# A change to a kernel

A Trainium2 kernel in raw Bass. Each change is traced through the code before it is run; then its result is given, and at the end why.

## The inputs

From the reference program:

~~~python
D_MODEL = 1024
BATCH = 1
SEQ = 512
DEPTH = 1
M_HEADS = 4
M_V_DIM = 128
M_QK_DIM = 64
M_CHUNK = 64
A_HEADS = 8
A_HEAD_DIM = 64
WINDOWS = (128, 512, 2048)
DILATIONS = (1, 4, 16)
ROT_DIM = A_HEAD_DIM // 4
ROPE_THETA = 500000.0
MIX_WIDTH = M_HEADS * M_V_DIM + A_HEADS * A_HEAD_DIM
IN_SPLITS = (M_HEADS * M_QK_DIM, M_HEADS * M_QK_DIM, M_HEADS * M_V_DIM, M_HEADS * M_V_DIM,
             4 * M_HEADS, A_HEADS * A_HEAD_DIM, A_HEADS * A_HEAD_DIM, A_HEADS * A_HEAD_DIM)
IN_COLS = sum(IN_SPLITS)
D_FF = 2816
N_MOD = 9
HALF_STEP = 0.5
EPS = 1e-6
NEG_INF = -1e30
DEPTH_2 = 2
RMS_EPS = 1e-6
LN_EPS = 1e-5
MIX_WIDTH_2 = D_MODEL
POOL_WIDTH = MIX_WIDTH_2 // 2
POOL_WINDOWS = (2, 4, 8, 16)
POOL_GROUPS = len(POOL_WINDOWS)
POOL_GROUP_DIM = POOL_WIDTH // POOL_GROUPS
SSM_WIDTH = MIX_WIDTH_2 - POOL_WIDTH
SSM_GROUP_DIM = 16
SSM_GROUPS = SSM_WIDTH // SSM_GROUP_DIM
SSM_STATE = 64
DT_MIN = 0.001
DT_MAX = 0.1
CONV_CHANNELS = D_MODEL
CONV_KERNEL = 31
def setup_inputs(seed=0):
    out = dict(first_inputs(seed))
    for name, value in second_inputs(seed + 1).items():
        if name != "x":
            out[name + "_2"] = value
    return out
def setup_inputs(seed=0):
    import zlib
    import numpy as np
    out = dict(_drawn_inputs(seed))
    spreads = {}
    factors = {'g_ffn1': 8.0,
     'g_mix': 7.428,
     'g_q': 8.0,
     'g_k': 8.0,
     'g_mh': 64.0,
     'g_ffn2': 8.0,
     'pool_scale_2': 3.244,
     'ssm_log_dt_2': 19.77,
     'ssm_a_re_2': 64.0,
     'ssm_a_im_2': 19.319,
     'ssm_b_re_2': 30.32,
     'ssm_b_im_2': 29.632,
     'ssm_c_re_2': 30.032,
     'ssm_c_im_2': 30.176,
     'conv_b_2': 4.371,
     'conv_ln_g_2': 2.742,
     'conv_ln_b_2': 8.0}
    for name, (base, spread) in spreads.items():
        noise = np.random.default_rng([zlib.crc32(name.encode()), seed]).standard_normal(out[name].shape)
        drawn = base * np.exp(spread * noise) if base else spread * noise
        out[name] = __import__('jax').numpy.asarray(drawn.astype(out[name].dtype))
    for name, factor in factors.items():
        out[name] = (out[name] * factor).astype(out[name].dtype)
    return out
~~~

## The kernel

This version passes the check below. Parts that the changes do not touch are left out, as marked.

~~~python
from contextlib import ExitStack
import numpy as np
import concourse.bass as bass
from concourse import mybir
F32 = mybir.dt.float32
F32R = mybir.dt.float32r
ALU = mybir.AluOpType
ACT = mybir.ActivationFunctionType
P = 128
S = 512
D = 1024
KT = D // P
# ... lines 13 to 29 left out
N_FIN, N_EVEN, N_ODD, N_LAST = 3, 4, 5, 6
# ... lines 31 to 41 left out
TURN = [6.28125, 0.0019350051879882812, 3.019916050561733e-07]
EVEN_IN = 16
S5_LOADS = 6 + 2 * 8 + 4
HALVES = [slice(0, 64), slice(64, 128)]
EVEN_TILES = [4, 5, 6, 7, 8, 0, 9, 1, 10, 2, 11, 3, 12, 13, 14, 15]
MAT = 8
SEC = 3
GLU_TILES = [0, 2, 1, 3]
# ... lines 50 to 56 stand in the diff
MH, AH, DH = 4, 8, 64
IN_TILES = ([("gates", 0, 1536)] + [("mq", t, t * P) for t in range(2)] + [("mk", t, 256 + t * P) for t in range(2)]
            + [("mv", t, 512 + t * P) for t in range(4)] + [("mo", t, 1024 + t * P) for t in range(4)]
            + [("aq", t, 1552 + t * P) for t in range(4)] + [("ak", t, 2064 + t * P) for t in range(4)]
            + [("av", t, 2576 + t * P) for t in range(4)])
FIRST, LATER = 13, 12
MSTEPS = 4 * MH
PER_STEP = LATER * KT // MSTEPS
# ... lines 65 to 78 left out
def constants():
# ... lines 80 to 82 left out
    ln_count = np.where(count > 0, np.log(np.maximum(count, 1)), -1e30).astype(f)
# ... lines 84 to 97 left out
    for h in range(MH):
# ... lines 99 to 101 left out
    return {"pool_edge": np.ascontiguousarray(np.broadcast_to(edge, (P, 4, 16))), "ident": np.eye(P, dtype=f), "ln_count": ln_count, "causal": causal,
            "rope_cos": np.tile(cos, (2, 1)), "rope_sin": np.tile(sin, (2, 1)),
            "swap": swap, "head_ones": heads, "pick": pick}
def upto(eng, sem, value):
    if isinstance(value, int) and value <= 0:
        return
    eng.wait_ge(sem, value)
def rounds(eng, first, last, body, peel=False):
    if peel:
        body(first)
        first += 1
    if first < last:
        with eng.Fori(first, last) as i:
# ... lines 115 to 119 left out
def build_program(nc, a, out):
    ctx = ExitStack()
    with ctx:
# ... lines 123 to 130 left out
        def sem(name):
            return ctx.enter_context(nc.semaphore(name))
# ... lines 133 to 172 left out
        vm = put("vm", [P, ST, MH, P + 1])
        va = put("va", [P, ST, S])
        mo = put("mo", [P, MH, S])
# ... lines 176 to 190 left out
        z_g = mo[0:GR, 0]
        li_g = mo[0:GR, 1]
        e_g = mo[0:GR, 2]
        lf_g = mo[0:GR, 3]
# ... lines 195 to 197 left out
        put = region(at_of["a_hi"], 2 * MH * S * 4)
        bm = put("bm", [P, 4, S])
        e_m = put("e_m", [P, 4, S])
        put = region(at_of["a_lo"], 2 * MH * S * 4)
        hm = put("hm", [P, MH, ST, P])
        dg = put("dg", [P, 2, 2, ST, P])
        put = region(at_of["a_hi"] + 2 * MH * S * 4, 2 * S * 4)
        ln_count = put("ln_count", [P, 7 * P])
        nm_d = nc.dram_tensor("nm_d", [GR, S], F32).ap()
        head_sq = mx[:, 1, 0:4 * MH]
# ... lines 208 to 245 left out
        pv = put("pv", [P, 2, 16 + S])
# ... lines 247 to 254 left out
        gb = put("gb", [P, 2, TAPS - 1 + S])
        pacc = put("pacc", [P, 2, S])
        cw = put("cw", [P, KT, TAPS])
        tap_of = [tmp2[:, 0], tmp2[:, 1], sq[:, 0], sq[:, 1]]
        cw_rows = put("cw_rows", [TAPS, D])
# ... lines 260 to 263 left out
        dgc = put("dgc", [P, sum(PE_TAPS), P])
        put = region(at_of["a_hi"] + KT * S * 4, 3 * S * 4)
        lsq = put("lsq", [P, 2, S])
        m0n = put("m0n", [P, S])
# ... lines 268 to 275 left out
        ps = [ctx.enter_context(nc.psum_tensor(f"ps{i}", [P, S], F32)) for i in range(8)]
        w_loaded = [sem(f"w_loaded{i}") for i in range(RING)]
        w_hi_ready = sem("w_hi_ready")
        w_split = sem("w_split")
        w_used = sem("w_used")
        const_in, x_in, zeroed = sem("const_in"), sem("x_in"), sem("zeroed")
        cols_t, cols_ready = sem("cols_t"), sem("cols_ready")
        x_t, x_ready, silu_c = sem("x_t"), sem("x_ready"), sem("silu_c")
        ada_in = [sem(f"ada_in{i}") for i in range(KT)]
        ada_done, ada_sum, mod_ready = sem("ada_done"), sem("ada_sum"), sem("mod_ready")
        sq_ready, sq_used, ln_ready, rs_ready = sem("sq_ready"), sem("sq_used"), sem("ln_ready"), sem("rs_ready")
# ... lines 287 to 292 stand in the diff
        mix_const = sem("mix_const")
        proj_read = sem("proj_read")
        g16_ready = sem("g16_ready")
        picked, g_chain = sem("picked"), sem("g_chain")
        lsig = sem("lsig")
        g_t, gcol_ready = sem("g_t"), sem("gcol_ready")
# ... lines 299 to 318 stand in the diff
                                                         sem("yt_ready"), sem("yp_done"))
        y_ready, pw_self, win_ready = sem("y_ready"), sem("pw_self"), sem("win_ready")
# ... lines 321 to 327 stand in the diff
        out_done = sem("out_done")
        cq_ready, var_sum, lr_ready = sem("cq_ready"), sem("var_sum"), sem("lr_ready")
        cn_ready, cs_ready, yo_ready, fin_ready = sem("cn_ready"), sem("cs_ready"), sem("yo_ready"), sem("fin_ready")
        out_t, out_copied, out_stored = sem("out_t"), [sem("out_copied0"), sem("out_copied1")], sem("out_stored")
        block = ctx.enter_context(nc.Block())
        def sublayer(sub):
            return gs[:, sub * KT:(sub + 1) * KT], mod[:, 3 * sub * KT:(3 * sub + 1) * KT]
        w_gu = [a["w_gu1"][0], a["w_gu2"][0]]
# ... lines 336 to 411 left out
        def _(pool):
# ... lines 413 to 428 left out
            for tile, name in ((swap, "swap"), (head_ones, "head_ones")):
                pool.dma_start(tile[:], a[name]).then_inc(mix_const, 16)
            pool.wait_ge(w_used, T_MIX)
            for tile, name in ((pick, "pick"), (causal, "causal"), (rope_cos, "rope_cos"),
                               (rope_sin, "rope_sin")):
                pool.dma_start(tile[:], a[name]).then_inc(mix_const, 16)
            pool.wait_ge(g_chain, 10)
            pool.dma_start(nm_d, neg_m[:]).then_inc(nm_stored, 16)
            pool.wait_ge(nm_stored, 16)
            for d in range(4):
                upto(pool, e_ready, 8 * (d - 1))
                for r in range(2):
# ... lines 441 to 447 stand in the diff
                pool.wait_ge(s5_rows, 1)
                for r in range(2):
                    half = slice(r * DH, (r + 1) * DH)
                    pool.dma_start(s_rows[0:16, half], by_half(a["ssm_a_re_2"][0])[r]).then_inc(s5_in, 16)
                    pool.dma_start(s_rows[32:48, half], by_half(a["ssm_a_im_2"][0])[r]).then_inc(s5_in, 16)
                    pool.dma_start(s_ldt[64:80, r:r + 1], by_half(a["ssm_log_dt_2"][0].unsqueeze(1))[r]).then_inc(s5_in, 16)
                for ri, name in enumerate(("re", "im")):
                    for r in range(2):
# ... lines 456 to 506 left out
                def by_powers(col, first, out_, minus):
                    full = [P, 4, L, SH]
                    p_r, p_i = (pw[:, r, first:first + L, 4 * t:4 * t + 4].rearrange("p d q -> p q d").unsqueeze(3)
# ... lines 510 to 571 left out
            def even_mixer():
# ... lines 573 to 579 left out
                def windows(g):
                    pool.wait_ge(even_read, 6 + 2 * g)
                    upto(pool, pd_ready, g)
                    src = pv[:, g % 2]
# ... lines 584 to 593 left out
                for t in range(2):
                    load_mats(t, 1)
                pool.dma_start(pool_w[:], a["pool_w_2"][0].rearrange("g c d -> c g d")).then_inc(pool_in, 16)
                pool.dma_start(edge[:], a["pool_edge"]).then_inc(pool_in, 16)
                pool.memset(xs[:, :, :, :, 0:1], 0.0)
                for kt in range(1, KT - 1):
                    pool.wait_ge(sq_ready, squares(N_EVEN, kt))
                    upto(pool, even_added, kt - 1)
# ... lines 602 to 609 stand in the diff
                        pool.wait_ge(v_ready, g + 1)
                        load_mats(2 + g, 0)
                    else:
                        pool.wait_ge(yc_done, g - 1)
                        load_mats(g, 1)
                    windows(g)
            def odd_mixer():
# ... lines 617 to 623 stand in the diff
                        upto(pool, pool_tap, m)
                        pool.wait_ge(tap_prod, m + 1)
                        pool.tensor_tensor(pacc[:, t % 2], pacc[:, t % 2], tap_of[m % 4], ALU.add).then_inc(pool_tap, 1)
            set_up()
            even_mixer()
            odd_mixer()
        @block.scalar
        def _(act):
            act.wait_ge(cols_ready, 1)
            act.activation(cs[:], cols[:, C_C:C_C + KT], ACT.Silu).then_inc(silu_c, 1)
            def hi(i, c):
                act.wait_ge(w_loaded[c % RING], i * 16 + (c // RING + 1) * 16)
                upto(act, w_used, i * RING + (c - RING + 1))
                act.activation(w_hi[:, c % RING], w_in[:, c % RING], ACT.Copy).then_inc(w_hi_ready, 1)
# ... lines 638 to 647 left out
            def two_squares(kt):
# ... lines 649 to 655 left out
                act.activation(tmp[:, 0] if kt == 0 else ring[:, 1], xT[:, kt], ACT.Square,
                               scale=cols[:, G_FINAL + kt:G_FINAL + kt + 1]).then_inc(sq_ready, 1)
            def scaled_hi(kt, g):
                act.activation(h_hi[:, kt], xT[:, kt], ACT.Copy, scale=g[:, kt:kt + 1]).then_inc(h_hi_ready, 1)
            def norm_rs(n):
# ... lines 661 to 665 left out
                act.activation(rs[:], ps[3 if n == N_ODD else 0][:], ACT.Ln, bias=eps[:], scale=1.0 / D).then_inc(ln_ready, 1)
                act.wait_ge(ln_ready, n + 1)
                act.activation(rs[:], rs[:], ACT.Exp, scale=-0.5).then_inc(rs_ready, 1)
            def final_and_even_rs():
                act.wait_ge(sq_used, SUMMED[N_FIN])
                act.activation(tmp2[:, 0], ps[0][:], ACT.Ln, bias=eps[:], scale=1.0 / D).then_inc(ln_ready, 1)
                act.wait_ge(ln_ready, N_FIN + 1)
                act.activation(tmp2[:, 1], tmp2[:, 0], ACT.Exp, scale=-1.0).then_inc(fin_chain, 1)
                act.wait_ge(fin_chain, 1)
                act.activation(tmp2[:, 0], tmp2[:, 0], ACT.Exp, scale=-0.5).then_inc(rs_ready, 1)
                act.wait_ge(fin_chain, 2)
                act.activation(tmp2[:, 1], tmp2[:, 1], ACT.Ln, bias=eps[:], scale=1.0 / D).then_inc(ln_ready, 1)
                act.wait_ge(ln_ready, N_EVEN + 1)
                act.activation(tmp2[:, 1], tmp2[:, 1], ACT.Exp, scale=-0.5).then_inc(rs_ready, 1)
            def modulate(m, shift):
                for kt in range(KT):
                    act.wait_ge(hn_ready, m * KT + kt + 1)
                    if shift is None:
                        act.activation(h_hi[:, kt], hn[kt % 4], ACT.Copy).then_inc(h_hi_ready, 1)
# ... lines 685 to 687 left out
            def ffn(n, norm_after, aside=None):
                for half in range(2):
                    t0, F0 = T_FFN[n] + half * 3 * HALF, (2 * n + half) * HALF
                    def hidden(i, f):
# ... lines 692 to 696 left out
                        act.activation(a_hi[:, bass.ds(i * (2 * S) + f * S, S)], tmp2[:, f % 2], ACT.Copy) \
# ... lines 698 to 722 left out
            for kt in range(KT + 1):
                if kt < KT:
                    act.wait_ge(x_t, kt + 1)
                    act.activation(xT[:, kt], ps[kt][:], ACT.Copy).then_inc(x_ready, 1)
# ... lines 727 to 736 left out
            def take(n, qk, v):
# ... lines 738 to 741 left out
                if what == "mq":
                    act.activation(mq[:, t], bank[:], ACT.Copy).then_inc(proj_read, 1)
                elif what == "mk":
                    act.activation(mk[:, t], bank[:], ACT.Copy, scale=0.125).then_inc(proj_read, 1)
                elif what in ("aq", "ak"):
                    g_at = G_Q if qk < 4 else G_K
                    upto(act, qk_done, qk - 1)
                    act.activation(tmp[:, qk % 2], bank[:], ACT.Copy, scale=cols[:, g_at:g_at + 1])
                    act.activation(tmp2[:, qk % 2], bank[:], ACT.Square).then_inc(proj_read, 1)
                elif what in ("mv", "av"):
# ... lines 752 to 754 left out
                    act.activation(sq[:, v % 2], bank[:], ACT.Copy).then_inc(proj_read, 1)
                elif what == "mo":
                    act.activation(mo[:, t], bank[:], ACT.Tanh, scale=0.5).then_inc(proj_read, 1)
            def project_posts():
                for n in range(FIRST):
# ... lines 760 to 765 left out
                    if n == 4:
                        act.wait_ge(g_chain, 11)
                        act.activation(exp_m[:], fm_g, ACT.Exp, scale=-1.0).then_inc(lsig, 1)
            def mlstm():
# ... lines 770 to 787 left out
                for i in range(MSTEPS):
                    for m in ends_at(i - 2):
                        if m < 8:
                            act.wait_ge(qk_sum, m + 1)
                            act.activation(rs2[:, m % 2], ps[2][:], ACT.Ln, bias=eps[:], scale=1.0 / DH).then_inc(qk_rs, 1)
                            act.wait_ge(qk_rs, 2 * m + 1)
                            act.activation(rs2[:, m % 2], rs2[:, m % 2], ACT.Exp, scale=-0.5).then_inc(qk_rs, 1)
# ... lines 795 to 806 left out
            def head_rs(j):
                both = head_sq[:, 8 * j:8 * j + 8]
                act.wait_ge(hsum, 2 * j + 2)
                act.activation(both, both, ACT.Ln, bias=eps[:], scale=1.0 / P).then_inc(hrs, 1)
                act.wait_ge(hrs, 2 * j + 1)
                act.activation(both, both, ACT.Exp, scale=-0.5).then_inc(hrs, 1)
            def head_hi(h):
                act.wait_ge(hy_ready, h + 1)
                act.activation(a_hi[:, h * S:(h + 1) * S], mo[:, h], ACT.Copy).then_inc(mix_hi, 1)
            def attention():
                for q in range(4 * MH + 4):
                    if q < 4 * MH:
                        for r in range(2):
                            s = 2 * q + r
                            act.wait_ge(s_max, s + 1)
                            act.activation(e_of[q % 4][:, r], e_of[q % 4][:, r], ACT.Exp, bias=mx[:, 0, s:s + 1], scale=-1.0,
                                           accum_out=mx[:, 2, s:s + 1]).then_inc(s_exp, 1)
                    if 2 <= q < 4 * MH + 2:
# ... lines 825 to 833 left out
            def pair_hi(i):
                act.wait_ge(pv_ready, 2 * i + 2)
                act.activation(a_hi[:, (MH + i) * S:(MH + i + 1) * S], ps[6 + i % 2][:], ACT.Copy).then_inc(mix_hi, 1)
            def copy_pt(q):
# ... lines 838 to 840 left out
                for r in range(2):
                    act.wait_ge(pt_t, 2 * q + r + 1)
                    act.activation(pt_a[:, q // 2 % 4, r, :, q % 2 * P:(q % 2 + 1) * P],
                                   ps[[2, 5][r]][:].rearrange("p (t q) -> p t q", q=P), ACT.Copy).then_inc(pt_ready, 1)
# ... lines 845 to 873 left out
            def even_mixer():
                for n in range(EVEN_IN):
                    hi(0, T_EVEN + n + 2)
                    t = (n - 7) // 2
                    if n == 7 + 2 * t and 0 <= t < 4:
                        act.wait_ge(yc_done, t + 1)
                        act.activation(uy[:, 0:S].rearrange("p (l q h) -> p q l h", l=L, q=4),
                                       ps[3][:].rearrange("p (q l h) -> p q l h", q=4, l=L), ACT.Copy).then_inc(yt_ready, 1)
# ... lines 882 to 884 left out
                    elif n < 12 and n % 2 == 0:
                        act.wait_ge(even_read, n + 1)
                        act.activation(zp[(n - 4) // 2], zp[(n - 4) // 2], ACT.Silu).then_inc(z_ready, 1)
                    elif n >= 12:
# ... lines 889 to 891 left out
                    if 0 <= t < 4:
                        act.wait_ge(uc_done, t + 1)
                        act.activation(uc[:, t].rearrange("p g c -> p (g c)"), ps[5][:], ACT.Copy).then_inc(uc_ready, 1)
                    t = n - 1
                    if 0 <= t < 4:
                        act.wait_ge(ut_done, t + 1)
                        for m in range(2):
                            ins = act.activation(
                                uy[0:NC].rearrange("p (g d h) -> p d g h", g=8, d=L)[:, 4 * m:4 * m + 4],
                                ps[3 + m][0:NC, :].rearrange("p (d g h) -> p d g h", d=4, g=8), ACT.Copy)
# ... lines 902 to 908 left out
                for q in range(4):
# ... lines 910 to 912 left out
                    act.activation(tmp[:, q % 2], ps[[6, 7, 2, 3][q]][:], ACT.Tanh, scale=0.5).then_inc(glu_t, 1)
                    act.wait_ge(gp_ready, q + 1)
                    act.activation(a_hi[:, (4 + q) * S:(5 + q) * S], tmp2[:, q % 2], ACT.Copy).then_inc(mix_hi, 1)
            def pool_hi(g):
                act.wait_ge(pp_ready, g + 1)
                act.activation(a_hi[:, g * S:(g + 1) * S], zp[g], ACT.Copy).then_inc(mix_hi, 1)
            def y_half(t):
                act.wait_ge(yc_done, 3)
                act.wait_ge(y_ready, t + 1)
                act.activation(y_hi[:, t], us[:, t], ACT.Copy).then_inc(yh_ready, 1)
            def odd_mixer():
# ... lines 924 to 926 left out
                for kt in range(KT):
                    act.wait_ge(hn_ready, 3 * KT + kt + 1)
                    if kt < KT - 1:
                        act.wait_ge(pair_read, kt + 1)
                    else:
                        act.wait_ge(w_used, T_ODD + 2)
                    act.activation(h_hi[:, kt], cv[:, 4 + kt % 4], ACT.Copy).then_inc(h_hi_ready, 1)
                act.wait_ge(odd_read, 1)
                act.activation(tmp[:, 0], tmp[:, 0], ACT.Tanh, scale=0.5).then_inc(odd_read, 1)
                for n in range(1, 3 * KT):
                    if n >= 2:
                        hi(0, T_ODD + n + 2)
# ... lines 939 to 944 stand in the diff
                        act.activation(zo[:, t], ps[n % 4][:], ACT.Silu).then_inc(odd_read, 1)
                        first_tap(t)
                    if n == 9:
                        act.wait_ge(mean_sum, 1)
                        act.activation(m0n[:], ps[6][:], ACT.Copy, scale=-1.0 / P).then_inc(m0_ready, 1)
                    for u in range(KT - 2):
                        if n == (10 + u if u < 2 else 3 * u + 7):
                            square_of(u)
                    if n >= 2:
                        u = n // 3 - (n % 3 < 2)
                        for k in range(*[(4, 9), (9, POOL_TAPS[u]), (0, 4)][n % 3]):
                            tap(u, k)
                    if 6 <= n < 6 + len(PE_OF) // 2 + 1:
                        act.wait_ge(cw_ready, 1)
# ... lines 959 to 965 stand in the diff
                    hi(0, T_OOUT + 2 + n)
                act.preload_act_table_set("natural_log_exp_and_others")
                square_of(KT - 1)
                act.wait_ge(mean_sum, 1 + KT)
                act.wait_ge(var_sum, KT - 1)
                act.activation(lsq[:, 0], ps[6][:], ACT.Square, scale=1.0 / D).then_inc(lr_ready, 1)
                act.activation(m0n[:], ps[6][:], ACT.Copy, scale=-1.0 / D).then_inc(m0_ready, 1)
                act.wait_ge(lr_ready, 2)
                act.activation(rs[:], lsq[:, 0], ACT.Ln, bias=ln_eps[:]).then_inc(lr_ready, 1)
                act.wait_ge(lr_ready, 3)
                act.activation(rs[:], rs[:], ACT.Exp, scale=-0.5).then_inc(lr_ready, 1)
                for t in range(KT + 1):
                    if t >= 3 and T_OOUT + t + 1 < T_END:
                        hi(0, T_OOUT + t + 1)
                    if t < KT:
                        act.wait_ge(cn_ready, t + 1)
                        upto(act, yo_ready, t - 1)
                        act.activation(tmp[:, t % 2], cv[:, t], ACT.Silu, scale=cols[:, LN_G + t:LN_G + t + 1],
                                       bias=cols[:, LN_B + t:LN_B + t + 1]).then_inc(cs_ready, 1)
# ... lines 985 to 990 stand in the diff
                act.activation(lsq[:, t % 2], cv[:, t], ACT.Square).then_inc(cq_ready, 1)
            def tap(t, k):
                m = of_tiles(POOL_TAPS, t) + k
                upto(act, pool_tap, m - 3)
                act.activation(tap_of[m % 4], gb[:, t % 2, 1 + k:1 + k + S], ACT.Copy, scale=cw[:, t, 1 + k:2 + k]) \
                    .then_inc(tap_prod, 1)
            def first_tap(t):
                act.wait_ge(g_ready, t + 1)
                upto(act, cv_ready, t - 1)
                act.activation(pacc[:, t % 2], gb[:, t % 2, 0:S], ACT.Identity, scale=cw[:, t, 0:1],
# ... lines 1001 to 1008 left out
            for kt in range(KT):
                act.wait_ge(x_new, X_ODD + kt + 1)
                square(N_LAST, kt)
                act.activation(xT[:, kt], xT[:, kt], ACT.Copy, scale=cols[:, G_LAST + kt:G_LAST + kt + 1]).then_inc(fin_ready, 1)
            act.wait_ge(sq_used, SUMMED[N_LAST])
            act.activation(rcol[:], ps[7][:, 0:ST], ACT.Ln, bias=eps[:], scale=1.0 / D).then_inc(ln_ready, 1)
            act.wait_ge(ln_ready, N_LAST + 1)
            act.activation(rcol[:], rcol[:], ACT.Exp, scale=-0.5).then_inc(rs_ready, 1)
            act.wait_ge(rs_ready, N_LAST + 1)
            for kt in (1, 3, 5):
                act.wait_ge(out_t, kt + 1)
                for st in range(ST):
                    ins = act.activation(o_rows[:, st, kt * P:(kt + 1) * P], ps[kt][:, st * P:(st + 1) * P], ACT.Copy,
                                         scale=rcol[:, st:st + 1])
                ins.then_inc(out_copied[1], 1)
# ... lines 1024 to 1029 stand in the diff
                dve.wait_ge(dve_self, chain[0])
            dve.wait_ge(cols_t, 1)
            dve.tensor_copy(cols[:], ps[0][:, 0:N_COLS]).then_inc(cols_ready, 1)
            dve.wait_ge(cols_t, 2)
            dve.tensor_copy(bada[:], ps[1][:, 0:72]).then_inc(cols_ready, 1)
            def lo(i, c):
                dve.wait_ge(w_hi_ready, i * RING + (c + 1))
                dve.tensor_tensor(w_lo[:, c % RING], w_in[:, c % RING], w_hi[:, c % RING].bitcast(F32),
                                  ALU.subtract).then_inc(w_split, 1)
            def ada_add(q, kt):
                acc = ada_sum_of(q)
                dve.wait_ge(ada_in[kt], q * 16 + 16)
                if kt == 0:
                    if not (isinstance(q, int) and q < 2):
                        dve.wait_ge(ada_sum, q)
                    dve.tensor_scalar(acc, ada_w[:, 0], cs[:, 0:1], None, ALU.mult).then_inc(ada_done, 1)
                else:
                    dve.wait_ge(ada_done, q * KT + kt)
                    dve.scalar_tensor_tensor(acc, ada_w[:, kt], cs[:, kt:kt + 1], acc,
# ... lines 1049 to 1057 left out
            def modulate(n, m, scale, shift):
                dve.wait_ge(rs_ready, n + 1)
                for kt in range(KT + 2):
                    if kt < KT:
                        if kt >= 4:
                            dve.wait_ge(h_ready, m * KT + kt - 3)
                        dve.scalar_tensor_tensor(hn[kt % 4], xT[:, kt], scale[:, kt:kt + 1], rs[:],
# ... lines 1065 to 1070 left out
            def add_square(n, kt):
                if 1 <= kt < KT - 1:
                    dve.wait_ge(sq_ready, squares(n, kt))
                    acc, src = rs[:], (sq if kt % 2 else tmp2)[:, 0] if n == N_FIN else sq[:, kt % 2]
# ... lines 1075 to 1078 left out
                    dve.tensor_tensor(acc, acc, src, ALU.add).then_inc(sq_added, 1)
# ... lines 1080 to 1162 left out
            def project_posts():
                for n in range(FIRST + 1):
                    if n < FIRST:
                        what, t, _ = IN_TILES[n]
                        lo(0, T_MIX + n + 2)
                        if what == "gates":
                            dve.wait_ge(w_used, T_MIX + n + 1)
                            dve.wait_ge(ada_sum, 9)
                            dve.tensor_scalar(g16[:], ps[0][0:16, :], cols[0:16, GATE_B:GATE_B + 1], None,
                                              ALU.add).then_inc(g16_ready, 1)
                    if n >= 1 and IN_TILES[n - 1][0] == "mv":
                        keep_v(n - 6, 4 + n % 2)
# ... lines 1175 to 1181 stand in the diff
                        gates_2()
                    if n == 6:
                        dve.wait_ge(g_t, 1)
                        dve.tensor_copy(gcol[:].rearrange("p k t r -> p (k t r)"), ps[7][:, 0:2 * ST * GR]).then_inc(gcol_ready, 1)
            def rotate_qk(m):
                dst = aq if m < 4 else ak
                if m == 0:
                    dve.wait_ge(mix_const, 6 * 16)
# ... lines 1190 to 1206 left out
            def gates_2():
# ... lines 1208 to 1213 left out
                for rows_, step in (((0, 4), 1), ((32, 36), -1)):
                    r = slice(*rows_)
                    dve.tensor_tensor_scan(aq[r, 0, ::step], aq[r, 2, ::step], mo[r, 3, ::step], 0.0,
# ... lines 1217 to 1295 left out
                keep_v(7, 2)
            def head_sum(h):
                dve.wait_ge(hsq_ready, h + 1)
                dve.tensor_reduce(head_sq[:, 4 * h:4 * h + 4], rs[:].rearrange("p (t q) -> p t q", q=P), mybir.AxisListType.X,
                                  ALU.add).then_inc(hsum, 1)
            def head_scale(h):
                dve.wait_ge(hrs, 2 * (h // 2) + 2)
                dve.tensor_tensor(hm[:, h], hm[:, h], head_sq[:, 4 * h:4 * h + 4].unsqueeze(2).to_broadcast([P, ST, P]),
# ... lines 1304 to 1310 stand in the diff
                dve.wait_ge(mix_hi, h + 1)
                at = slice(h * S, (h + 1) * S)
                dve.tensor_tensor(a_lo[:, at], mo[:, h], a_hi[:, at].bitcast(F32), ALU.subtract).then_inc(mix_ready, 1)
            def attention():
# ... lines 1315 to 1321 stand in the diff
                            s = 2 * q + r
                            dve.wait_ge(s_ready, s + 1)
                            upto(dve, pt_t, s - 7)
                            dve.tensor_tensor_reduce(e_of[q % 4][:, r], ps[SCORE_BANKS[s % 4]][:],
                                                     ln_count[:, (3 - q % 4) * P:(3 - q % 4) * P + S], -1.0, 3e38,
                                                     ALU.add, ALU.min, mx[:, 0, s:s + 1]).then_inc(s_max, 1)
                    if 1 <= q <= 4 * MH:
                        s = 2 * q - 2
                        dve.wait_ge(s_exp, s + 2)
                        link(dve.reciprocal(mx[:, 3, s:s + 2], mx[:, 2, s:s + 2]))
                        for r in range(2):
                            e = e_of[(q - 1) % 4][:, r]
                            dve.tensor_scalar(e, e, mx[:, 3, s + r:s + r + 1], None, ALU.mult).then_inc(p_norm, 1)
# ... lines 1335 to 1344 left out
            def pair_lo(i):
                dve.wait_ge(mix_hi, MH + i + 1)
                at = slice((MH + i) * S, (MH + i + 1) * S)
# ... lines 1348 to 1427 left out
            def even_mixer():
# ... lines 1429 to 1460 left out
                    dve.wait_ge(yh_ready, t + 1)
                    dve.tensor_tensor(y_lo[:, t], us[:, t], y_hi[:, t].bitcast(F32), ALU.subtract).then_inc(yl_ready, 1)
                def take(n):
                    dve.wait_ge(w_used, T_EVEN + n + 1)
                    if n < 4:
                        if n == 0:
                            dve.wait_ge(mats_in[0][0], 16)
                        dst = us[:, n]
# ... lines 1469 to 1475 stand in the diff
                        dst = zs[:, n - 12]
                    dve.tensor_tensor(dst, ps[{0: 2, 1: 6}.get(n, n % 2)][:], rs[:], ALU.mult).then_inc(even_read, 1)
                dve.wait_ge(rs_ready, N_FIN + 1)
                dve.wait_ge(fin_chain, 1)
                dve.tensor_tensor(tmp2[:, 1], tmp2[:, 1], ps[1][:], ALU.mult).then_inc(fin_chain, 1)
                lo(0, T_EVEN + 2)
                dve.wait_ge(rs_ready, N_EVEN + 1)
                link(dve.tensor_tensor(rs[:], tmp2[:, 1], tmp2[:, 0], ALU.mult))
# ... lines 1484 to 1486 left out
                for n in range(GP + 2):
# ... lines 1488 to 1500 left out
                    if n in (7, 9, 11, 13):
                        g = (n - 7) // 2
                        dve.wait_ge(win_ready, g + 1)
                        dve.scalar_tensor_tensor(pv[:, g % 2, 16:], pads[:, g % 2, 16:], 0.5 ** (g + 1),
                                                 pv[:, g % 2, 16:], ALU.mult, ALU.subtract).then_inc(pd_ready, 1)
# ... lines 1506 to 1531 left out
            def odd_mixer():
# ... lines 1533 to 1544 left out
                                          ALU.subtract).then_inc(h_ready, 1)
                    if kt == 3:
                        lo(0, T_ODD + 3)
                dve.wait_ge(w_used, T_ODD + 2)
                dve.tensor_tensor(tmp[:, 0], ps[0][:], rs[:], ALU.mult).then_inc(odd_read, 1)
                dve.tensor_tensor(gb[:, 0, TAPS - 1:], ps[1][:], rs[:], ALU.mult).then_inc(pair_read, 1)
                dve.wait_ge(cw_t, 1)
                dve.wait_ge(mix_ready, 2 * KT)
# ... lines 1553 to 1578 stand in the diff
                        dve.wait_ge(pool_tap, of_tiles(POOL_TAPS, t + 1))
                        dve.wait_ge(pe_tap, t - 5)
                        link(dve.tensor_tensor(cv[:, t], pacc[:, t % 2], ps[t - 6][:], ALU.add))
                        link(dve.tensor_tensor(cv[:, t], cv[:, t], ps[4][:], ALU.add))
                        dve.tensor_tensor(cv[:, t], cv[:, t], ps[5][:], ALU.add).then_inc(cv_ready, 1)
                    else:
                        dve.wait_ge(pool_tap, of_tiles(POOL_TAPS, t + 1))
                        link(dve.tensor_tensor(cv[:, t], pacc[:, t % 2], ps[4][:], ALU.add))
                        dve.tensor_tensor(cv[:, t], cv[:, t], ps[5][:], ALU.add).then_inc(cv_ready, 1)
                def centre(t):
                    dve.wait_ge(cv_ready, t + 1)
                    dve.wait_ge(m0_ready, 1)
                    dve.tensor_tensor(cv[:, t], cv[:, t], m0n[:], ALU.add).then_inc(cc_ready, 1)
                for n in range(3 * KT + 3):
# ... lines 1593 to 1595 left out
                    if n == 1:
                        dve.wait_ge(odd_read, 2)
                        dve.wait_ge(pair_read, KT)
                        dve.scalar_tensor_tensor(gb[:, 0, TAPS - 1:], tmp[:, 0], 1.0, gb[:, 0, TAPS - 1:],
                                                 ALU.add, ALU.mult).then_inc(g_ready, 1)
                    if n % 3 == 0 and t >= 2:
                        merge(t - 2)
                    if n == 9:
                        centre(0)
                        centre(1)
                    if n % 3 == 1 and 1 < n < 3 * KT:
                        dve.wait_ge(w_used, T_ODD + n + 1)
# ... lines 1608 to 1613 stand in the diff
                        taps(t - 1, n % 3)
                merge(KT - 1)
                for n in range(2):
                    lo(0, T_OOUT + 2 + n)
                def deviate(t):
                    dve.wait_ge(cv_ready, KT)
                    dve.wait_ge(m0_ready, 2)
                    return dve.tensor_tensor(cv[:, t], cv[:, t], m0n[:], ALU.add)
# ... lines 1622 to 1660 left out
        def _(pe):
# ... lines 1662 to 1675 left out
            def norm_total(n, bank, acc):
# ... lines 1677 to 1681 left out
                pe.matmul(ps[bank][:], ones[:], acc, start=True, stop=False)
# ... lines 1683 to 1772 left out
            def project_in():
                for n in range(FIRST + 1):
# ... lines 1775 to 1784 left out
                    if n == 1:
                        pe.wait_ge(g16_ready, 1)
                        pe.wait_ge(mix_const, 6 * 16)
# ... lines 1788 to 1799 left out
            def mlstm():
# ... lines 1801 to 1827 left out
                def parts_of_tiles(first):
                    for j in range(first, first + PER_STEP // 2):
# ... lines 1830 to 1873 left out
            def pair_scores(q):
# ... lines 1875 to 1879 left out
                for r in range(2):
                    s = 2 * q + r
                    part = slice(r * DH, (r + 1) * DH)
                    upto(pe, s_max, s - 3)
                    pe.matmul(ps[SCORE_BANKS[s % 4]][:], aq[part, i, tt * P:(tt + 1) * P], ak[part, i, :],
                              start=True, stop=True).then_inc(s_ready, 1)
            def attention():
                def back(q):
# ... lines 1888 to 1890 left out
                    for r in range(2):
                        s = 2 * q + r
                        pe.wait_ge(p_norm, s + 1)
# ... lines 1894 to 1897 left out
                def values(j):
                    i = j // 2
                    pe.wait_ge(pt_ready, 4 * j + 4)
                    if i == 1:
                        pe.wait_ge(hy_ready, MH)
                    if i >= 2:
                        pe.wait_ge(mix_ready, MH + i - 1)
# ... lines 1905 to 1911 left out
                for q in range(4 * MH + 3):
                    if 0 < q < 4 * MH:
# ... lines 1914 to 1918 left out
                    if 2 <= q < 4 * MH + 2:
                        back(q - 2)
                    if q == 4 * MH + 1:
                        pe.wait_ge(s_max, 8 * MH)
# ... lines 1923 to 1987 left out
            def even_mixer():
# ... lines 1989 to 2007 left out
                        for r in range(2):
                            part = slice(r * DH, (r + 1) * DH)
                            for ri in range(2):
                                mm = pe.matmul(ps[6 + t % 2][part, (ri * 4 + q) * NC:(ri * 4 + q + 1) * NC],
                                               mat(t, 0, ri, q)[:, part], uc[:, t, 4 * r + q], start=True, stop=True)
                    mm.then_inc(v_ready, 1)
                def outputs(t):
# ... lines 2015 to 2021 stand in the diff
                        for r, part in enumerate(HALVES):
                            pe.matmul(ps[3][part, at], uc[:, t, 4 * r + q], of_toep[:, :, 4 * r + q],
                                      start=True, stop=False, skip_group_check=True)
                        for ri in range(2):
                            for part in HALVES:
                                mm = pe.matmul(ps[3][part, at], xs[part, t % 2, ri, q, 0:NC], mat(t, 1, ri, q)[part],
                                               start=False, stop=(ri == 1), skip_group_check=True)
# ... lines 2029 to 2038 left out
                for n in range(EVEN_IN):
# ... lines 2040 to 2066 left out
                    if n in (8, 10, 12, 14):
# ... lines 2068 to 2070 left out
                        pe.matmul(ps[2][:], pool_w[:, g], pv[:, g % 2, 16:], start=True, stop=True) \
# ... lines 2072 to 2084 left out
            def odd_mixer():
# ... lines 2086 to 2088 left out
                def pe_taps(t):
                    first = of_tiles(PE_TAPS, t)
                    pe.wait_ge(g_ready, t + 1)
                    pe.wait_ge(dgc_ready, first + PE_TAPS[t])
                    pe.wait_ge(odd_read, 2 * KT - 2 + t - 6 + 1)
                    for j in range(PE_TAPS[t]):
                        k = PE_OF[first + j][1]
                        mm = pe.matmul(ps[t - 6][:], dgc[:, first + j], gb[:, t % 2, k:k + S],
                                       start=(j == 0), stop=(j == PE_TAPS[t] - 1))
                    mm.then_inc(pe_tap, 1)
                def mean(t):
                    if t == 0:
                        pe.wait_ge(m0_ready, 1)
                    pe.wait_ge(cc_ready if t < 2 else cv_ready, t + 1)
                    pe.matmul(ps[6][:], ones[:], cv[:, t], start=(t == 0), stop=(t == KT - 1)).then_inc(mean_sum, 1)
                pe.wait_ge(cw_in, 16)
# ... lines 2105 to 2116 left out
                for t in range(KT):
                    mm = pe.transpose(ps[5][:, t * 32:t * 32 + TAPS], cw_rows[:, t * P:(t + 1) * P],
                                      ident[0:TAPS, 0:TAPS])
                mm.then_inc(cw_t, 1)
                for n in range(2, 3 * KT):
                    upto(pe, odd_read, n - 2 - (n - 1) // 3)
                    upto(pe, g_ready, (n - 4 + 2) // 3)
# ... lines 2124 to 2133 left out
                    if n == 8:
                        pe.wait_ge(cv_ready, 1)
                        pe.matmul(ps[6][:], ones[:], cv[:, 0], start=True, stop=True).then_inc(mean_sum, 1)
# ... lines 2137 to 2216 left out
~~~

## The check

Each version is built for the chip and then run in the instruction-level simulator with its race detector on. The run must end, and the outputs must be finite and agree with the reference within bounds. A version can fail by a data race, a semaphore race, a deadlock, NaN or inf, wrong values, a read of memory that it has not written, or a refusal by the build. The simulator fills memory that was never written with NaN and refuses most reads of bytes that still belong to an earlier tile. The race detector takes semaphore waits and drains, with what follows from them, as order. Queue order serves between TensorE's matmuls and transposes, except in the row-tile case below; on another engine it does not order a compute instruction's write after an earlier compute instruction's read, whatever the distance. It also counts as data races, when nothing orders them, two engines on one PSUM bank and 32-partition quadrant, reads included; two matmuls from different row tiles of one tiling mode into one bank and quadrant; and two Pool instructions in which different Q7 cores both read or both write the same 16 partitions, the cores being counted from each operand's start partition. A wait on an engine's compute instruction covers its earlier compute instructions. Most reads of SBUF or PSUM bytes last written under another tensor's name are refused, padding included.

## Change 1, to the kernel above

~~~diff
--- before.py
+++ after.py
@@ -50,7 +50,8 @@
 TAPS = 31
 PE_TAPS = [0] * 6 + [8, 9]
 POOL_TAPS = [13] * 6 + [11, 8]
-DVE_TAPS = [TAPS - 1 - p - q for p, q in zip(POOL_TAPS, PE_TAPS)]
+ACT_TAPS = [2, 2] + [1] * 6
+DVE_TAPS = [TAPS - 1 - p - q - r for p, q, r in zip(POOL_TAPS, PE_TAPS, ACT_TAPS)]
 PE_OF = [(t, 1 + POOL_TAPS[t] + j) for t in range(8) for j in range(PE_TAPS[t])]
 def of_tiles(taps, t):
     return sum(taps[:max(t, 0)])
@@ -287,6 +288,7 @@
         sq_added, even_added, fin_chain, z_ready, pair_read = sem("sq_added"), sem("even_added"), sem("fin_chain"), sem("z_ready"), sem("pair_read")
         gs_ready = sem("gs_ready")
         hn_ready, h_hi_ready, h_ready = sem("hn_ready"), sem("h_hi_ready"), sem("h_ready")
+        begun = sem("begun")
         silu_ready, prod_ready, a_hi_ready, a_ready = sem("silu_ready"), sem("prod_ready"), sem("a_hi_ready"), sem("a_ready")
         down_done, x_new = sem("down_done"), sem("x_new")
         dve_self = sem("dve_self")
@@ -299,20 +301,19 @@
         qk_sum, qk_rs, rot_read = sem("qk_sum"), sem("qk_rs"), sem("rot_read")
         qk_rot, qk_done = sem("qk_rot"), sem("qk_done")
         v_t, v_done = sem("v_t"), sem("v_done")
-        mo_done = sem("mo_done")
         nm_stored, bm_in = sem("nm_stored"), [sem("bm_in0"), sem("bm_in1")]
         sc_ready, dg_ready, e_ready = sem("sc_ready"), sem("dg_ready"), sem("e_ready")
         p_ready, p_used, num_ready = sem("p_ready"), sem("p_used"), sem("num_ready")
         hsq_ready, hsum, hrs, hm_ready = sem("hsq_ready"), sem("hsum"), sem("hrs"), sem("hm_ready")
         head_t, hy_ready, mix_hi, mix_ready = sem("head_t"), sem("hy_ready"), sem("mix_hi"), sem("mix_ready")
-        lnc_in, s_ready, s_max, s_exp, p_norm = sem("lnc_in"), sem("s_ready"), sem("s_max"), sem("s_exp"), sem("p_norm")
+        s_ready, s_max, s_exp, p_norm = sem("s_ready"), sem("s_max"), sem("s_exp"), sem("p_norm")
         pt_t, pt_ready, pv_ready = sem("pt_t"), sem("pt_ready"), sem("pv_ready")
         s5_in, s5_rows, s5_t, s5_cols = sem("s5_in"), sem("s5_rows"), sem("s5_t"), sem("s5_cols")
         turn_ready, trig_ready = sem("turn_ready"), sem("trig_ready")
         xm_ready, wb_t, wb_copied, wb_stored = sem("xm_ready"), sem("wb_t"), sem("wb_copied"), [sem("wb_stored0"), sem("wb_stored1")]
         ca_stored, toep_stored, pool_self = sem("ca_stored"), sem("toep_stored"), sem("pool_self")
         mats_in = [[sem("b_in0"), sem("b_in1")], [sem("c_in0"), sem("c_in1")]]
-        pool_in, pads_zero = sem("pool_in"), sem("pads_zero")
+        pool_in, edges_zero = sem("pool_in"), sem("edges_zero")
         even_read, ut_done, ut_ready, uc_done, uc_ready = (sem("even_read"), sem("ut_done"), sem("ut_ready"),
                                                            sem("uc_done"), sem("uc_ready"))
         v_ready, st_ready, yc_done, yt_ready, yp_done = (sem("v_ready"), sem("st_ready"), sem("yc_done"),
@@ -321,7 +322,7 @@
         pd_ready, pool_mixed, pp_ready = sem("pd_ready"), sem("pool_mixed"), sem("pp_ready")
         yh_ready, yl_ready, glu_t, glu_read, gp_ready = (sem("yh_ready"), sem("yl_ready"), sem("glu_t"),
                                                          sem("glu_read"), sem("gp_ready"))
-        cw_in, cw_t, cw_ready, odd_zero = sem("cw_in"), sem("cw_t"), sem("cw_ready"), sem("odd_zero")
+        cw_in, cw_t, cw_ready = sem("cw_in"), sem("cw_t"), sem("cw_ready")
         tap_ready, g_ready, odd_read, pool_tap = sem("tap_ready"), sem("g_ready"), sem("odd_read"), sem("pool_tap")
         tap_prod, dgc_ready, pe_tap, m0_ready = sem("tap_prod"), sem("dgc_ready"), sem("pe_tap"), sem("m0_ready")
         cv_ready, tap_done, mean_sum, cc_ready = sem("cv_ready"), sem("tap_done"), sem("mean_sum"), sem("cc_ready")
@@ -441,7 +442,7 @@
                     row = d % 2 * 32 + d // 2 * 2 + r
                     pool.dma_start(bm[:, d % 2 * 2 + r], nm_d[row:row + 1, :].to_broadcast([P, S])).then_inc(bm_in[d % 2], 16)
             pool.wait_ge(qk_done, 8)
-            pool.dma_start(ln_count[:], a["ln_count"]).then_inc(lnc_in, 16)
+            pool.dma_start(ln_count[:], a["ln_count"]).then_inc(mix_const, 16)
             def set_up():
                 pool.wait_ge(mix_ready, KT)
                 pool.memset(s_rows[:], 0.0).then_inc(s5_rows, 1)
@@ -602,8 +603,8 @@
                     pool.tensor_tensor(tmp[:, 0], tmp[:, 0], (sq if kt % 2 else tmp2)[:, 1], ALU.add).then_inc(even_added, 1)
                 pool.wait_ge(w_used, T_EVEN)
                 pool.memset(pads[:, :, 0:16], 0.0)
-                pool.memset(pv[:, :, 0:16], 0.0).then_inc(pads_zero, 1)
-                pool.wait_ge(pads_zero, 1)
+                pool.memset(pv[:, :, 0:16], 0.0).then_inc(edges_zero, 1)
+                pool.wait_ge(edges_zero, 1)
                 pool.wait_ge(pool_in, 32)
                 for g in range(4):
                     if g < 2:
@@ -617,7 +618,7 @@
                 pool.wait_ge(mix_ready, 2 * KT)
                 pool.dma_start(cw_rows[:], a["conv_w_2"][0]).then_inc(cw_in, 16)
                 pool.memset(ln_eps[:], 1e-5)
-                pool.memset(gb[:, :, 0:TAPS - 1], 0.0).then_inc(odd_zero, 1)
+                pool.memset(gb[:, :, 0:TAPS - 1], 0.0).then_inc(edges_zero, 1)
                 for t in range(KT):
                     pool.wait_ge(tap_ready, t + 1)
                     for m in range(of_tiles(POOL_TAPS, t), of_tiles(POOL_TAPS, t + 1)):
@@ -939,6 +940,8 @@
                     act.wait_ge(w_used, T_ODD + n + 1)
                     t = n // 3
                     if n % 3 == 0:
+                        begin(t - 1)
+                    if n % 3 == 0:
                         upto(act, g_ready, t - 1)
                         act.activation(tmp[:, t % 2], ps[n % 4][:], ACT.Tanh, scale=0.5).then_inc(odd_read, 1)
                     if n % 3 == 2:
@@ -959,7 +962,10 @@
                         for m in range(2 * (n - 6), min(2 * (n - 6) + 2, len(PE_OF))):
                             u, k = PE_OF[m]
                             act.activation(dgc[:, m], ident[:], ACT.Copy, scale=cw[:, u, k:k + 1]).then_inc(dgc_ready, 1)
-                for k in range(4, POOL_TAPS[KT - 1]):
+                for k in range(4, 6):
+                    tap(KT - 1, k)
+                begin(KT - 1)
+                for k in range(6, POOL_TAPS[KT - 1]):
                     tap(KT - 1, k)
                 square_of(KT - 2)
                 for n in range(2):
@@ -985,6 +991,16 @@
                     if t >= 1:
                         act.wait_ge(yo_ready, t)
                         act.activation(a_hi[:, (t - 1) * S:t * S], zo[:, t - 1], ACT.Copy).then_inc(mix_hi, 1)
+            def begin(t):
+                act.wait_ge(g_ready, t + 1)
+                upto(act, cv_ready, t)
+                k = TAPS - DVE_TAPS[t] - ACT_TAPS[t]
+                if t < 2:
+                    act.activation(ps[4][:], gb[:, t % 2, k:k + S], ACT.Copy, scale=cw[:, t, k:k + 1])
+                else:
+                    act.activation(ps[4][:], m0n[:], ACT.Copy)
+                k += ACT_TAPS[t] - 1
+                act.activation(ps[5][:], gb[:, t % 2, k:k + S], ACT.Copy, scale=cw[:, t, k:k + 1]).then_inc(begun, 1)
             def square_of(t):
                 act.wait_ge(cc_ready if t < 2 else cv_ready, t + 1)
                 upto(act, var_sum, t - 1)
@@ -1024,6 +1040,7 @@
         @block.vector
         def _(dve):
             chain = [0]
+            mo_done = [0] * MH
             def link(ins):
                 chain[0] += 1
                 ins.then_inc(dve_self, 1)
@@ -1175,7 +1192,9 @@
                     if n >= 1 and IN_TILES[n - 1][0] == "mo":
                         h = n - 1 - (FIRST - MH)
                         dve.wait_ge(proj_read, n - 1)
-                        dve.tensor_scalar(mo[:, h], mo[:, h], 0.5, 0.5, ALU.mult, ALU.add).then_inc(mo_done, 1)
+                        dve.tensor_scalar(mo[:, h], mo[:, h], 0.5, 0.5, ALU.mult, ALU.add).then_inc(dve_self, 1)
+                        chain[0] += 1
+                        mo_done[h] = chain[0]
                     if n == 1:
                         gates_1()
                     if n == 3:
@@ -1304,7 +1323,7 @@
                                   ALU.mult).then_inc(hm_ready, 1)
             def head_out(h):
                 dve.wait_ge(head_t, h + 1)
-                dve.wait_ge(mo_done, h + 1)
+                dve.wait_ge(dve_self, mo_done[h])
                 dve.scalar_tensor_tensor(mo[:, h], ps[7 if h else 2][:], cols[:, G_MH + h:G_MH + h + 1], mo[:, h],
                                          ALU.mult, ALU.mult).then_inc(hy_ready, 1)
             def head_lo(h):
@@ -1315,7 +1334,7 @@
                 for q in range(4 * MH + 5):
                     if q < 4 * MH:
                         if q == 0:
-                            dve.wait_ge(lnc_in, 16)
+                            dve.wait_ge(mix_const, 7 * 16)
                         if q == 2:
                             dve.wait_ge(p_used, 2 * MSTEPS)
                         for r in range(2):
@@ -1469,7 +1488,7 @@
                     elif n < 12 and n % 2 == 0:
                         dst = zp[(n - 4) // 2]
                     elif n < 12:
-                        dve.wait_ge(pads_zero, 1)
+                        dve.wait_ge(edges_zero, 1)
                         dst = pv[:, (n - 5) // 2 % 2, 16:]
                         upto(dve, pool_mixed, (n - 5) // 2 - 1)
                     else:
@@ -1553,26 +1572,18 @@
                 dve.tensor_scalar(cw[:], ps[5][:, 0:KT * 32].rearrange("p (t k) -> p t k", k=32)[:, :, 0:TAPS],
                                   0.5, None, ALU.mult).then_inc(cw_ready, 1)
                 dve.wait_ge(cw_ready, 1)
-                dve.wait_ge(odd_zero, 1)
+                dve.wait_ge(edges_zero, 2)
                 def taps(t, third):
                     first = TAPS - DVE_TAPS[t]
                     base = of_tiles(DVE_TAPS, t)
                     dve.wait_ge(g_ready, t + 1)
+                    if third == 0:
+                        dve.wait_ge(begun, t + 1)
                     for k in range(first + third * DVE_TAPS[t] // 3, first + (third + 1) * DVE_TAPS[t] // 3):
                         acc = ps[4 + (k - first) % 2][:]
                         upto(dve, tap_done, base + (k - first) - 1)
-                        if k < first + 2:
-                            upto(dve, cv_ready, t)
-                        if k == first and t >= 2:
-                            dve.wait_ge(m0_ready, 1)
-                            dve.scalar_tensor_tensor(acc, gb[:, t % 2, k:k + S], cw[:, t, k:k + 1], m0n[:],
-                                                     ALU.mult, ALU.add).then_inc(tap_done, 1)
-                        elif k < first + 2:
-                            dve.tensor_scalar(acc, gb[:, t % 2, k:k + S], cw[:, t, k:k + 1], None, ALU.mult) \
-                                .then_inc(tap_done, 1)
-                        else:
-                            dve.scalar_tensor_tensor(acc, gb[:, t % 2, k:k + S], cw[:, t, k:k + 1], acc,
-                                                     ALU.mult, ALU.add).then_inc(tap_done, 1)
+                        dve.scalar_tensor_tensor(acc, gb[:, t % 2, k:k + S], cw[:, t, k:k + 1], acc,
+                                                 ALU.mult, ALU.add).then_inc(tap_done, 1)
                 def merge(t):
                     dve.wait_ge(tap_done, of_tiles(DVE_TAPS, t + 1))
                     if PE_TAPS[t]:
@@ -1608,6 +1619,7 @@
                         dve.wait_ge(odd_read, 2 * t + 2)
                         upto(dve, tap_done, of_tiles(DVE_TAPS, t - 1))
                         upto(dve, tap_prod, of_tiles(POOL_TAPS, t - 1))
+                        upto(dve, begun, t - 1)
                         dve.scalar_tensor_tensor(gb[:, t % 2, TAPS - 1:], tmp[:, t % 2], 1.0, ps[n % 4][:],
                                                  ALU.add, ALU.mult).then_inc(g_ready, 1)
                     if t:
@@ -2015,7 +2027,7 @@
                     pe.wait_ge(mats_in[1][t % 2], 16 * (t // 2 + 1))
                     pe.wait_ge(st_ready, t + 1)
                     if t == 0:
-                        pe.wait_ge(pads_zero, 1)
+                        pe.wait_ge(edges_zero, 1)
                     of_toep = mats[:, t % 2, 2].rearrange("p (l g h) -> p l g h", l=L, g=8)
                     for q in range(4):
                         at = slice(q * P, (q + 1) * P)
~~~

### Trace

1. The hunks, in order.
   - `ACT_TAPS = [2, 2] + [1] * 6` is new and `DVE_TAPS` shrinks by it.
   - Semaphore `begun` is added.
   - `mo_done` and `lnc_in` leave as semaphores, `pads_zero` becomes `edges_zero`, and `odd_zero` is dropped.
   - The `ln_count` DMA now increments `mix_const`.
   - The Pool memsets of pads/pv and of `gb` both increment `edges_zero`.
   - ScalarE calls `begin(t - 1)` at n % 3 == 0, and `begin(KT - 1)` after the loop between taps 5 and 6 of tile 7.
   - `begin(t)` writes ps[4] and ps[5] from `gb`, `cw` or `m0n`.
   - On VectorE, `mo_done` is a Python list of `dve_self` counts, and `head_out` waits on it.
   - VectorE attention waits `mix_const` for 7 * 16.
   - VectorE and PE wait `edges_zero` for 1, and later VectorE waits for 2.
   - VectorE `taps` only accumulates, after `begun`.
   - The `gb` rewrite waits `begun` for t - 1.

2. Tap counts. Tile 0: 30 - 13 - 0 - 2 = 15 VectorE taps. `begin` starts at 31 - 15 - 2 = 14, writes tap 14 to ps[4] and tap 15 to ps[5], and VectorE starts at 16. Tile 3: 16 VectorE taps, ps[4] gets `m0n`, ps[5] gets tap 14, VectorE starts at 15. Tile 6: 10 taps, `begin` at 20, VectorE from 21; pool covers 1..11 and PE 12..19. Tile 7: 12 taps, `begin` at 18, VectorE from 19; pool covers 1..8 and PE 9..17. Each tap is covered once. Bank parity `(k - first) % 2` now starts at ps[4] with either content, and the merge adds both banks, so the sum is unaffected by it.

3. `mix_const`. Swap and head_ones give 32, and four more DMAs give 96. The seventh is issued after `pool.wait_ge(qk_done, 8)`. The printed waits for 96, on VectorE in `rotate_qk(0)` and on PE at n == 1, precede the work behind `qk_done` 8, so the seventh DMA's partial increments cannot meet them. The wait for 112 needs all seven in full. The Trainium skill page on DMA warns about two DMAs in flight sharing a semaphore; here the wait takes the complete total.

4. `edges_zero`. Both increments are by Pool, the second after `mix_ready` reaches 2 * KT. The waits for 1 (Pool, VectorE n = 5.., PE `outputs(0)`) lie in the even mixer, ahead of that point. The wait for 2 needs the `gb` memset. Nothing is lost.

5. `mo_done`. IN_TILES indices 9..12 are "mo", so n = 10..13 gives h = 0..3. Each multiply increments `dve_self` and raises `chain[0]`, so Python and semaphore counts agree. A later `link` waits for a total that includes these. `head_out(h)` waits for the recorded count, which covers that multiply. The index range fits `[0] * MH`.

6. Can ps[4] and ps[5] collide? `begin(t)` waits `cv_ready` for t, so `merge(t - 1)`, the last VectorE reader, has finished; VectorE `taps(t, 0)` waits `begun` for t + 1. For t = 0, ps[5] was read by the `cw` tensor_scalar, which VectorE waits out through `cw_ready` before giving `g_ready` 1, and `begin(0)` waits `g_ready` 1. The second activation carries `begun` and covers the first. fp32 ScalarE writes to PSUM are legal by the Trainium skill's PSUM page, and one 512-column fp32 output is one bank.

7. Does any wait close a circle? At n = 3t ScalarE waits `cv_ready` t - 1, from `merge(t - 2)`, which VectorE issues at its own n = 3t before `taps(t - 1, 0)`. That merge needs pool taps of tile t - 2. ScalarE produced their last products at n = 3(t - 1) + 1. For n = 3: `begin(0)` needs `g_ready` 1 only. For n = 12: `begin(3)` needs `merge(2)`, whose products ended at n = 10. Last: `begin(7)` needs `merge(6)`, hence `pe_tap` 1, whose printed waits (`g_ready` 7, `dgc_ready` 8, `odd_read` 15) are already served; the place of PE's call is left out. The printed lines form no circle.

8. Is `gb` overwritten too early? At VectorE n = 3t + 1 the rewrite of slot t % 2 waits `begun` for t - 1, that is `begin(t - 2)`, the reader of the same slot. For t = 2 it waits `begun` 1, tile 0. That hazard is closed.

9. Who writes `m0n` before `begin` reads it? Only two printed writes exist. The first is `if n == 9:` `act.wait_ge(mean_sum, 1)` then `act.activation(m0n[:], ps[6][:], ACT.Copy, scale=-1.0 / P).then_inc(m0_ready, 1)`; the second follows the loop. The old VectorE code had `if k == first and t >= 2: dve.wait_ge(m0_ready, 1)`. That wait is removed, and `begin` has none. The ScalarE loop by hand:
   - n = 3 calls `begin(0)`, and n = 6 calls `begin(1)`. Both take the `t < 2` branch and read `gb`.
   - n = 9 has t = 3, so `begin(2)` runs. It takes the else branch: `act.activation(ps[4][:], m0n[:], ACT.Copy)`.
   - This call stands before the Tanh of n = 9, and the `if n == 9:` block that first writes `m0n` comes after it in the same trip.

10. Does `begin(2)` contain a wait that could bring the write forward? It waits `g_ready` 3 and `cv_ready` 2. The writer is a later instruction on the same ScalarE queue, which the Trainium skill describes as strict FIFO, so it cannot run first. `m0n` is placed by `put` in `region(at_of["a_hi"] + KT * S * 4, 3 * S * 4)` after `lsq`, bytes that earlier served other names: `ln_count` starts at the same offset and covers 7 * 128 * 4 = 3584 bytes, while `m0n` starts 4096 bytes in. Under its own name `m0n` has no contents at this moment. Whether the bytes are unwritten or hold another tensor's data, the read is refused.

11. Later trips: `begin(3)` at n = 12 reads `m0n` after `g_ready` 4, which VectorE gives after `centre(0)` waited `m0_ready` 1, so that read is ordered. The n = 9 write of `m0n` also follows the `begin(2)` read on ScalarE with no wait on `begun`, a possible write-after-read race, but the bad read comes earlier.

12. Weighing: the renamed semaphores and tap arithmetic hold. The `m0n` read at n = 9 precedes the first write of that tensor on every schedule, and is met before the possible race on the same bytes. The forecast is a refused read of memory not written under its name.

Verdict before the run: it reads memory that it has not written, or goes out of bounds (chance of passing: 4 in 100).

### Result

The version read memory that it had not written, or went out of bounds.

~~~text
RuntimeError: Attempt to read data for sbuf tensor m0n_136 (id: 93) accessed memory that's potentially conflicting with
  - zs_121 (line 166, 
~~~

## Trying a fix

Steps 9 and 10 found this: the message's `m0n_136` (id 93) is the source of `begin(2)` at n = 9, and `zs_121` (line 166) is the earlier name on its bytes. The message is cut after that line. Both the order and the lost `m0_ready` wait need repair.

~~~diff
--- before.py
+++ after.py
@@ -941,6 +941,4 @@
                     t = n // 3
                     if n % 3 == 0:
-                        begin(t - 1)
-                    if n % 3 == 0:
                         upto(act, g_ready, t - 1)
                         act.activation(tmp[:, t % 2], ps[n % 4][:], ACT.Tanh, scale=0.5).then_inc(odd_read, 1)
@@ -951,4 +949,6 @@
                         act.wait_ge(mean_sum, 1)
                         act.activation(m0n[:], ps[6][:], ACT.Copy, scale=-1.0 / P).then_inc(m0_ready, 1)
+                    if n % 3 == 0:
+                        begin(t - 1)
                     for u in range(KT - 2):
                         if n == (10 + u if u < 2 else 3 * u + 7):
@@ -999,4 +999,5 @@
                     act.activation(ps[4][:], gb[:, t % 2, k:k + S], ACT.Copy, scale=cw[:, t, k:k + 1])
                 else:
+                    act.wait_ge(m0_ready, 1)
                     act.activation(ps[4][:], m0n[:], ACT.Copy)
                 k += ACT_TAPS[t] - 1
~~~

The n = 9 write now precedes `begin(2)`, which waits for it. That write needs `mean_sum` 1, hence `merge(0)`, which VectorE issues at n = 6, so no circle forms. The second `m0n` write follows `cv_ready` 8, and so `begun` 8 and the last read. The remaining risk is a hidden race on ps[4] at `begin(0)`, whose earlier users stand in left-out lines. Passing is likely. Chance of passing: 85 in 100.

The patched version passed the check.

The run confirms that the moved `begin` call and the wait together pass the check; no hunk was tested alone, and the patched version was not run on a chip. The patch cures the fault and keeps the change. `begin` now stands behind the trip's Tanh, and `begin(2)`'s ps[5] write also waits for the mean. The forecast puts ps[4]'s earlier users in left-out lines; `ps[3 + m][0:NC, :]` is a printed one.

## Why change 1 failed

A read on the engine that also produces its value needs the producer ahead of it in the queue, and waits or an explicit drain that order it after the producer's completion. In the passing kernel VectorE read `m0n` after `dve.wait_ge(m0_ready, 1)`, and ScalarE had no printed read ahead of its own write. The change dropped that wait and put a ScalarE read ahead of the n = 9 write.

The ScalarE queue alone does not supply the second half: on trn2, with no semaphore between the two, a ScalarE accumulator output was read stale as the next op's `scale` operand.

A chip would be harmed: by the code, old data would enter ps[4] for tile 2 in place of the negated mean, and `merge(2)` would add it to `cv[:, 2]`. Not run. The refusal of bytes written under another name is the check's stated rule.

The trace in hindsight. The forecast before the first run was right. Step 9 decided it, by running ScalarE to n = 9, and step 10 showed that no wait inside `begin(2)` could help. Recounted, the taps of tiles 0, 3, 6 and 7 start on VectorE at 16, 15, 21 and 19, as step 2 has them. Step 10 left open whether the bytes were unwritten or held another tensor; the message names another tensor on them, whose placement is in left-out lines. Step 7 rested partly on the unprinted place of PE's `pe_taps` call. The possible write-after-read race of step 11 was not reported. The patched version lacks it: the n = 9 write now precedes `begin(2)`, and the second write waits for `mean_sum` 1 + KT, behind `merge(7)` and so `begun` 8.

To carry over. When a read moves to the engine that also produces the value, find the first trip that takes the reading branch and check that the write stands before it in the queue, in that trip or earlier, and that waits or an explicit drain order the read after the write's completion.
